# Two-layer network: convolution, attention and gated feed-forward over 512 tokens

A Trainium2 kernel in Tile, and a series of changes to it. Each change is traced through the code, then its result is given.

The kernel computes two layers built from convolution, memory attention, token attention, spatial gating and feed-forward over 512 tokens held as eight [128, 512] tiles `x`. Most fp32 products are formed by `mm3` from a high and a low part, so most weights are loaded by DMA into `wraw`, split on ScalarE and VectorE into `whi` and `wlo`, and used by TensorE into `mm` PSUM tiles. Generators yield after each group of matmuls, and `tick` then issues one entry of `back` and any due `later` call, which interleaves the vector work with the matmuls. Activations, operands and results share the 34 slots of tag `op`; a slot passes on only after the last access to its tile. The framework sets the semaphores, and inside `tc.manual_schedule()` the instructions keep the order of the code.

## The inputs

The reference program's inputs, by name, type and shape:

~~~text
x: float32 [1, 512, 1024]
mem: float32 [1, 256, 1024]
g_mix: float32 [2, 1024]
w_in_a: float32 [1, 1024, 1792]
b_glu: float32 [1, 1536]
w_dw_a: float32 [1, 31, 768]
b_dw_a: float32 [1, 768]
ln_g: float32 [1, 768]
ln_b: float32 [1, 768]
g_kv: float32 [1024]
w_kvf: float32 [1024, 1548]
b_f: float32 [12]
w_in_b: float32 [1, 1024, 1024]
g_mem: float32 [1024]
w_mem_kv: float32 [2, 1024, 512]
w_out: float32 [2, 1024, 1024]
g_ffn: float32 [2, 1024]
w_up: float32 [2, 1024, 5632]
w_dw_f: float32 [2, 3, 5632]
b_dw_f: float32 [2, 5632]
w_down: float32 [2, 2816, 1024]
g_final: float32 [1024]
w_in_2: float32 [2, 1024, 2816]
w_out_2: float32 [2, 1024, 1024]
pre_g_2: float32 [2, 1024]
post_g_2: float32 [2, 1024]
ln_a_g_2: float32 [2, 512]
ln_a_b_2: float32 [2, 512]
spatial_w_2: float32 [2, 8, 128, 128]
spatial_b_2: float32 [2, 8, 128]
q_norm_g_2: float32 [2, 64]
k_norm_g_2: float32 [2, 64]
~~~

## The kernel

This version passes the check below. Parts that the changes do not touch are left out, as marked.

~~~python
from collections import deque
from contextlib import ExitStack
import concourse.bass as bass
import concourse.tile as tile
from concourse import mybir
from concourse._compat import with_exitstack
F32 = mybir.dt.float32
F32R = mybir.dt.float32r
I32 = mybir.dt.int32
AF = mybir.ActivationFunctionType
ALU = mybir.AluOpType
AX = mybir.AxisListType
ENG = mybir.EngineType
S = 512
D = 1024
KD = 8
MEM = 256
DFF = 2816
NP = DFF // 128
CH = 768
TAPS = 31
STEPS = 6
TAP0 = 4 * STEPS
NT = TAPS - TAP0
VW = S + 32
VAW = 256 + 12
RMS_EPS = 1e-6
LN_EPS = 1e-5
GROUPS = [list(range(0, 6)), list(range(6, 12)), list(range(12, 17)), list(range(17, 22))]
def ffn_steps():
    steps, todo = [], []
    for g, pairs in enumerate(GROUPS):
        for n, i in enumerate(pairs):
            steps.append(("pair", i))
            if n >= 1:
                steps += todo[:3]
                todo = todo[3:]
        steps += todo
        todo = [("down", g, m) for m in range(8)]
    return steps + todo
def weight_plan():
    plan = []
    def add(*names, cols=1024):
        plan.extend((n, cols) for n in names)
    for i in range(3):
        add(f"ga.{i}", f"gg.{i}")
    add("mk0.0", "mk0.1", "mv0.0", "mv0.1", "qm0.0", "qm0.1")
    for i in range(3, 6):
        add(f"ga.{i}", f"gg.{i}")
    add(*[f"cd.{i}" for i in range(6)], cols=128 * STEPS)
    add("mk1.0", "mk1.1", "o0.0", "o0.1", "mv1.0", "mv1.1")
    for l in range(2):
        if l == 1:
            add("qm1.0", "qm1.1")
            add(*[f"q.{t}" for t in range(6)])
            add("va.0", "va.1", cols=3 * VAW)
            add("va.2", cols=2 * VAW)
            add("vb.0", "vb.1")
            add(*[f"k.{t}" for t in range(6)])
            add("vc.0", "vc.1")
        add(*[f"o{l}.{m}" for m in range(0 if l else 2, 8)])
        for st in ffn_steps():
            if st[0] == "pair":
                add(f"ug{l}.{st[1]}", f"uv{l}.{st[1]}")
            else:
                add(f"dn{l}.{st[1]}.{st[2]}", cols=128 * len(GROUPS[st[1]]))
    for l in range(2):
        add(f"bk{l}")
        add(*[f"bq{l}.{t}" for t in range(4)])
        add(*[f"bw{l}.{c}" for c in range(4)])
        add(f"bv{l}", f"bh{l}.0", f"bh{l}.1", f"bh{l}.2", f"ws{l}", f"bh{l}.3")
        add(*[f"bu{l}.{t}" for t in range(4)])
        add(*[f"bg{l}.{t}" for t in range(4)])
# ... lines 74 to 79 left out
PLAN, OFFS, WTOTAL = weight_plan()
ORDER = [n for n, _ in PLAN]
PCOLS = [
    ("g_mix", 16), ("b_glu", 12), ("w_dw_a", 6 * NT), ("b_dw_a", 6), ("ln_g", 6), ("ln_b", 6),
    ("g_kv", 8), ("b_f", 1), ("fq", 3), ("fk", 3), ("g_mem", 8), ("g_ffn", 16), ("w_dw_f", 2 * 44 * 3), ("b_dw_f", 88),
    ("g_final", 8), ("pre_g", 16), ("post_g", 16), ("qn", 2), ("kn", 2), ("onehot", 12), ("sel", 2),
    ("lng2", 8), ("lnb2", 8),
# ... lines 87 to 91 left out
PTOTAL = _at
OPB = 34
YB = 16
FOXS = (3,)
WRAW = 3
WLO = 3
WHI = 4
THB = 4
GF = 2
WARM = 16
VB = 3
SUBS = 4
@with_exitstack
def two_blocks_kernel(ctx: ExitStack, tc: tile.TileContext, xT, memT, wflat, params, ident_d, mask_d,
                      rope, sbrow, pgrow, out):
    nc = tc.nc
    V, A, G, T = nc.vector, nc.scalar, nc.gpsimd, nc.tensor
    gp = ctx.enter_context(tc.tile_pool(name="gp", bufs=1))
    pp = ctx.enter_context(tc.tile_pool(name="pp", bufs=1, space=bass.MemoryType.PSUM))
    def op(dt=F32R, n="op"):
        return gp.tile([128, 512], dt, tag="op", name=n, bufs=OPB)
    def ps(tag, bufs):
        return pp.tile([128, 512], F32, tag=tag, name=tag, bufs=bufs)
    def ps_mm():
        return ps("mm", 4)
    def ps_s():
        return ps("s", 2)
    def ps_t():
        return ps("t", 2)
    def small(shape, n, bufs=4):
        return gp.tile(shape, F32, tag=n, name=n, bufs=bufs)
    prm = gp.tile([128, PTOTAL], F32, name="prm")
    gmix = gp.tile([128, 16], F32, name="gmix")
    ident = gp.tile([128, 128], F32, name="ident")
    identr = gp.tile([128, 128], F32R, name="identr")
    maskr = gp.tile([128, 128], F32R, name="maskr")
    mraw = op(F32, "mraw")[:, :128]
    ones = gp.tile([128, 128], F32, name="ones")
    onesr = gp.tile([128, 128], F32R, name="onesr")
    gfp = gp.tile([128, 8], F32, name="gfp")
    qg8 = gp.tile([128, 2], F32, name="qg8")
    x = [gp.tile([128, S], F32, name=f"x{k}") for k in range(KD)]
    def P(name, i=0, w=1):
        if name == "g_mix":
            return gmix[:, i:i + w]
        o = POFF[name][0] + i
        return prm[:, o:o + w]
    def tt(o, a, b, f):
        V.tensor_tensor(out=o, in0=a, in1=b, op=f)
    def stt(o, a, s, b, f0, f1):
        V.scalar_tensor_tensor(out=o, in0=a, scalar=s, in1=b, op0=f0, op1=f1)
    def ts(o, a, s1, f0, s2=None, f1=None):
        if f1 is None:
            V.tensor_scalar(out=o, in0=a, scalar1=s1, scalar2=None, op0=f0)
        else:
            V.tensor_scalar(out=o, in0=a, scalar1=s1, scalar2=s2, op0=f0, op1=f1)
    def act(o, a, f, **k):
        A.activation(out=o, in_=a, func=f, **k)
    def f32(ap):
        return ap.bitcast(F32)
    def mm(o, l, r, start, stop):
        T.matmul(out=o, lhsT=l, rhs=r, start=start, stop=stop)
    def mm3(o, lh, ll, rh, rl, start, stop):
        mm(o, lh, rh, start, False)
        mm(o, lh, rl, False, False)
        mm(o, ll, rh, False, stop)
    clock = [0]
    delayed = []
    back = deque()
    def later(n, fn):
        delayed.append((clock[0] + n, fn))
    def tick():
        clock[0] += 1
        while delayed and min(d[0] for d in delayed) <= clock[0]:
            i = min(range(len(delayed)), key=lambda j: delayed[j][0])
            delayed.pop(i)[1]()
        if back:
            back.popleft()()
    def flush():
        while delayed:
            i = min(range(len(delayed)), key=lambda j: delayed[j][0])
            delayed.pop(i)[1]()
    def drain():
        while back or delayed:
            tick()
    def run(gen, n=None):
        for _ in gen:
            tick()
            if n is not None:
                n -= 1
                if n == 0:
                    return False
        return True
    def chain(gens):
        for g in gens:
            yield from g
    def split(src, hi, lo, n=0):
        A.copy(hi, src)
        if n:
            later(n, lambda: tt(lo, src, f32(hi), ALU.subtract))
        else:
            tt(lo, src, f32(hi), ALU.subtract)
# ... lines 194 to 201 left out
    def wdma_to(i):
        while wat["dma"] <= min(i, len(ORDER) - 1):
            n = wat["dma"]
            off, c = OFFS[ORDER[n]]
            raws[n] = gp.tile([128, 1024], F32, tag="wraw", name="wraw", bufs=WRAW)
            nc.sync.dma_start(out=raws[n][:, :c], in_=wflat[off:off + 128 * c].rearrange("(p c) -> p c", p=128))
            wat["dma"] += 1
    def wsplit_to(i):
        while wat["split"] <= min(i, len(ORDER) - 1):
            n = wat["split"]
            wdma_to(n)
            if ORDER[n][:2] in ("cd", "ws"):
                return
            c = OFFS[ORDER[n]][1]
            raw = raws.pop(n)
            hi = gp.tile([128, 1024], F32R, tag="whi", name="whi", bufs=WHI)
            lo = gp.tile([128, 1024], F32R, tag="wlo", name="wlo", bufs=WLO)
            split(raw[:, :c], hi[:, :c], lo[:, :c])
            parts[n] = hi, lo
            wat["split"] += 1
            wdma_to(n + 2)
# ... lines 223 to 226 left out
        wat["split"] += 1
        return raws.pop(i)
    def weights(name):
        i = ORDER.index(name)
        wsplit_to(i)
        return i, parts.pop(i)
    def mt(name, ops, evac, ks=None, ahead=2):
        i, (hi, lo) = weights(name)
        o = ps_mm()
        n = len(ops)
        w = ops[0][0].shape[-1]
        for e, k in enumerate(ks or range(n)):
            c = slice(k * 128, (k + 1) * 128)
            mm3(o[:, :w], hi[:, c], lo[:, c], ops[k][0], ops[k][1], e == 0, e == n - 1)
            if e == 1:
                wsplit_to(i + ahead)
            yield
        evac(o)
    def mts(names, ops, evacs):
        ws = []
        for n in names:
            i, w = weights(n)
            ws.append(w)
        os = [ps_mm() for _ in names]
        for k in range(KD):
            c = slice(k * 128, (k + 1) * 128)
            for (hi, lo), o in zip(ws, os):
                mm3(o, hi[:, c], lo[:, c], ops[k][0], ops[k][1], k == 0, k == KD - 1)
            yield
        wsplit_to(i + 2)
        for e, o in zip(evacs, os):
            e(o)
    def token_major(names, ops, width, per, evac, ahead=2):
        nb = ops[0][0].shape[-1] // 128
        os = [ps_mm() for _ in range(nb)]
        for c, n in enumerate(names):
            i, (hi, lo) = weights(n)
            for kk in range(min(per, KD - c * per)):
                k = c * per + kk
                w = slice(kk * width, (kk + 1) * width)
                for t in range(nb):
                    b = slice(t * 128, (t + 1) * 128)
                    mm3(os[t][:, :width], ops[k][0][:, b], ops[k][1][:, b], hi[:, w], lo[:, w],
                        k == 0, k == KD - 1)
                    if kk == 0 and t == 1:
                        wsplit_to(i + ahead)
                    yield
        for t in range(nb):
            evac(t, os[t])
    def token_blocks(names, ops, width, per, evac):
        ws = []
        for n in names:
            i, w = weights(n)
            ws.append(w)
        for t in range(ops[0][0].shape[-1] // 128):
            o = ps_mm()
            b = slice(t * 128, (t + 1) * 128)
            for k in range(KD):
                hi, lo = ws[k // per]
                w = slice(k % per * width, (k % per + 1) * width)
                mm3(o[:, :width], ops[k][0][:, b], ops[k][1][:, b], hi[:, w], lo[:, w], k == 0, k == KD - 1)
                if k % 2:
                    yield
# ... lines 290 to 292 left out
    def colsum(srcs, rhs, w=1):
        nb = srcs[0].shape[-1] // 128
        o = ps_t()
        ov = o[:, :nb * len(srcs) * w].rearrange("p (b s w) -> p b s w", b=nb, w=w)
        for s, src in enumerate(srcs):
            for b in range(nb):
                mm(ov[:, b, s, :], src[:, b * 128:(b + 1) * 128], rhs, True, True)
        return ov
    def rsqrt(o, v):
        n = v.shape[-1]
        i = gp.tile([128, 40], I32, tag="rsi", name="rsi", bufs=1)[:, :n]
        t = gp.tile([128, 40], F32, tag="rst", name="rst", bufs=1)[:, :n]
        ts(i, v.bitcast(I32), 1, ALU.logical_shift_right)
        ts(o.bitcast(I32), i, -1.0, ALU.mult, float(0x5F3759DF), ALU.add)
        for _ in range(3):
            tt(t, o, o, ALU.mult)
            stt(t, t, -0.5, v, ALU.mult, ALU.mult)
            stt(o, t, 1.5, o, ALU.add, ALU.mult)
    def spread_a(r, w=128):
        nb = r.shape[1]
        R = gp.tile([128, 4, 128], F32, tag="spread", name="spread", bufs=1)
        V.tensor_copy(R[:, :nb, :].rearrange("p b (g w) -> p b g w", w=w),
                      r.unsqueeze(3).to_broadcast([128, nb, 128 // w, w]))
        return R, nb
    def spread_b(Rn, dst):
        R, nb = Rn
        o = ps_t()
        for b in range(nb):
            T.transpose(out=o[:, b * 128:(b + 1) * 128], in_=R[:, b, :], identity=ident)
        A.copy(dst, o[:, :nb * 128])
    def rb_tile():
        return gp.tile([128, S], F32, tag="rb", name="rb", bufs=1)
    class Sq:
        def __init__(self, n=S, tag="ss"):
            self.ss = gp.tile([128, n], F32, tag=tag, name=tag, bufs=1)
            self.n = n
            self.first = True
        def add(self, src, n=0, **k):
            if self.first:
                act(self.ss, src, AF.Square, **k)
                self.first = False
                return
            q = gp.tile([128, S], F32, tag="sq", name="sq", bufs=2)[:, :self.n]
            act(q, src, AF.Square, **k)
            if n:
                later(n, lambda: tt(self.ss, self.ss, q, ALU.add))
            else:
                tt(self.ss, self.ss, q, ALU.add)
    class Norm:
        def __init__(self, sq, d=D, eps=RMS_EPS):
            self.sq, self.d, self.eps = sq, d, eps
        def a(self):
# ... lines 345 to 351 left out
        def b(self, dst=None):
            self.rb = rb_tile() if dst is None else dst
            spread_b(self.R, self.rb)
    def feed(k, gname, gi, sq=None, h=None, n=0):
        h = h or (op(), op())
        split_scaled(x[k], P(gname, gi + k), h[0], h[1], n)
        if sq is not None:
            sq.add(x[k], n)
        return h
    def residual(hs, sq, gname, gi):
        def done(m, o):
            tt(x[m], x[m], o, ALU.add)
            hs.append(feed(m, gname, gi, sq, None, 1))
        return done
    HALVES = ((slice(0, 64), slice(64, 128)), (slice(64, 128), slice(0, 64)))
    def stack_hi(src, tiles, dup):
        for hh, (r, o) in enumerate(HALVES):
            t = tiles[2 * hh] if dup else tiles[hh]
            A.copy(t[r], src[r])
            if dup:
                A.copy(t[o], src[r])
    def stack_lo(src, tiles, dup):
        for hh, (r, o) in enumerate(HALVES):
            if dup:
                h, l = tiles[2 * hh], tiles[2 * hh + 1]
                tt(l[r], src[r], f32(h[r]), ALU.subtract)
                A.copy(l[o], f32(l[r]))
            else:
                t = tiles[hh]
                tt(t[o], src[r], f32(t[r]), ALU.subtract)
    class Pair:
# ... lines 383 to 404 left out
        def exps(self, hh, i):
            nk = self.nks[i]
            p = self.wp.tile([128, nk], F32, tag=f"p{i}", name=f"p{i}", bufs=3)
            self.p[hh][i] = p
            c = 4 * hh + i
            act(p, self.s[:, :nk], AF.Exp, bias=self.nm, scale=self.scale(hh, i) if self.scale else 1.0,
                accum_out=self.sums[:, c:c + 1])
        def first(self, j):
            return next(i for i, nk in enumerate(self.nks) if nk > j * 128)
        def turn(self, hh, j):
# ... lines 415 to 419 left out
        def turn_out(self, hh, j):
            w = (4 - self.first(j)) * 128
            th = self.wp.tile([128, S], F32, tag="th", name="th", bufs=THB)[:, :w]
# ... lines 423 to 438 left out
        def sums_b(self):
            self.rb = self.wp.tile([128, S], F32, tag="arb", name="arb", bufs=1)
            spread_b(self.R, self.rb)
        def finish(self):
            on = self.wp.tile([128, S], F32, tag="on", name="on", bufs=1)
            tt(on, self.o, self.rb, ALU.mult)
            self.sink(on)
    def attention(pairs, fill):
        for n in range(len(pairs) + 1):
            a = pairs[n] if n < len(pairs) else None
            b = pairs[n - 1] if n else None
            if a:
                a.begin()
            for g in range(8):
                hh, i = divmod(g, 4)
                if not a and g > b.nj:
                    break
                turn = b and g < b.nj
                if a:
                    a.scores(hh, i)
                if turn:
                    b.turn(0, g)
                    b.turn(1, g)
                if b and 0 < g <= b.nj:
                    b.product(g - 1)
                if a:
                    a.maxima(hh, i)
                if turn:
                    b.turn_out(0, g)
                    b.turn_out(1, g)
                if a:
                    a.exps(hh, i)
                if b and g == 0:
                    b.sums_a()
                if b and g == 1:
                    b.sums_b()
                fill(n, g)
                if b and g == b.nj:
                    b.finish()
    def mem_attention(wp, qs, ks, vs, outs, qd_tile):
        pairs = []
        for t in range(2):
            def value(j, t=t):
                c = slice(j * 256 + t * 128, j * 256 + (t + 1) * 128)
                return vs[:, c]
            def sink(on, t=t):
                outs[t] = (op(), op())
                split(on, outs[t][0], outs[t][1], 1)
            p = Pair(wp, [256] * 4, value, False, sink)
            def prep(p=p, t=t):
                qd = [qd_tile() for _ in range(4)]
                stack_hi(qs[t], qd, True)
                stack_lo(qs[t], qd, True)
                p.terms = [[(qd[2 * hh + a], ks[t][:, hh * 256:(hh + 1) * 256]) for a in range(2)]
                           for hh in range(2)]
# ... lines 494 to 497 left out
    wp0 = ln0.enter_context(tc.tile_pool(name="l0", bufs=1, reuse_waits="tile"))
    dp = ln0.enter_context(tc.tile_pool(name="dram", bufs=1, space=bass.MemoryType.DRAM))
    part = ExitStack()
    wp = part.enter_context(tc.tile_pool(name="l0a", bufs=1, reuse_waits="tile"))
# ... lines 502 to 513 left out
    for c in range(4):
# ... lines 515 to 517 left out
        mem_raw.append(m)
    sq = Sq()
    norm = Norm(sq)
    m_sq = Sq(MEM, "ss2")
    m_norm = Norm(m_sq)
    mem_ops = []
    mrb = wp0.tile([128, MEM], F32, name="mrb")
    def mem_feed(c):
        hi, lo = op(), op()
        for a in range(2):
            cs = slice(a * MEM, (a + 1) * MEM)
            m_sq.add(mem_raw[c][:, cs])
            split_scaled(mem_raw[c][:, cs], P("g_mem", 2 * c + a), hi[:, cs], lo[:, cs])
            mem_ops.append((hi[:, cs], lo[:, cs]))
    vc = []
    vs = op(F32, "vs")
    parked = []
    raws4 = {}
    def load(i):
        raws4[i] = wp0.tile([128, 4, VW - 4], F32, tag="vr", name="vr", bufs=3)
        for r in range(4):
            nc.gpsimd.dma_start(out=raws4[i][32 * r:32 * r + 32, :, :],
                                in_=parked[i].rearrange("(g c) n -> c g n", g=4)[:, :, r:r + VW - 4])
    def conv(i):
        w = raw_weights(f"cd.{i}")
        o = ps_mm()
        for t in range(STEPS):
            for g in range(4):
                c = (t * 4 + g) * 32
                mm(o[32 * g:32 * g + 32, :], w[:, c:c + 32], raws4[i][:, g, 4 * t:4 * t + S],
                   t == 0, t == STEPS - 1)
            yield
        tt(vc[i], o, vc[i], ALU.add)
        if i == 0:
            back.extend([centre_c, centre_a, centre_b, lambda: centred(0)])
            back.extend([lambda j=j: centred(j) for j in range(1, 6)])
        elif i < 5:
            back.append(lambda: moments(i))
    def last_taps(i, v):
        y = op(F32, "vc")
        vc.append(y)
        def tap(n):
            src, w = v[:, TAP0 + n:TAP0 + n + S], P("w_dw_a", i * NT + n)
            if n == 0:
                act(y, src, AF.Identity, scale=w, bias=P("b_dw_a", i))
            else:
                stt(y, src, w, y, ALU.mult, ALU.add)
        back.extend([lambda n=n: tap(n) for n in range(NT)])
    centre = {}
    vq = Sq()
    def centre_c():
        centre["c"] = colsum([vc[0]], ones[:, 0:1])[:, :, 0, 0]
    def centre_a():
        mu = small([128, 4], "mu")
        ts(mu, centre["c"], 1.0 / 128, ALU.mult)
        centre["R"] = spread_a(mu.unsqueeze(2))
    def centre_b():
        centre["b"] = op(F32, "mub")
        spread_b(centre["R"], centre["b"])
    def centred(i):
        tt(vc[i], vc[i], centre["b"], ALU.subtract)
        if i == 0:
            moments(0)
    def moments(i):
        vq.add(vc[i])
        if i:
            tt(vs, vs if i > 1 else vc[0], vc[i], ALU.add)
    def gated(i, oa, og):
        v = wp0.tile([128, VW], F32, tag="v", name="v", bufs=VB)
        V.memset(v[:, :30], 0.0)
        V.memset(v[:, S + 30:], 0.0)
        g = wp0.tile([128, S], F32, tag="gg", name="gg", bufs=1)
# ... lines 590 to 593 left out
        d = dp.tile([128, VW], F32, tag="vd", name="vd", bufs=6)
# ... lines 595 to 600 left out
    with tc.manual_schedule():
# ... lines 602 to 617 left out
        for m, k in order + [(1, KD - 1)]:
# ... lines 619 to 622 left out
            if m == 0:
                if k + 3 < KD:
                    h.append(feed(k + 3, "g_mix", 0))
                if k > 2:
                    for _ in range(2):
                        if done < KD:
                            sq.add(x[done])
                            done += 1
        V.memset(ones, 1.0)
        A.copy(identr, ident)
        A.copy(maskr, mraw)
        A.copy(onesr, ones)
        tt(gfp, P("g_final", 0, 8), P("pre_g", 0, 8), ALU.mult)
        ts(qg8, P("qn", 0, 2), 0.125, ALU.mult)
        wsplit_to(3)
    pause = [lambda: None] * 5
    back.extend(pause[:4])
    back.append(norm.a)
    back.extend(pause)
    back.append(norm.b)
    back.append(lambda: gated(0, *hold))
    back.extend([lambda c=c: mem_feed(c) for c in range(4)])
    back.extend(pause + pause[:3])
    back.append(m_norm.a)
    back.extend(pause)
    back.append(lambda: m_norm.b(mrb))
    def gate(i):
        pair = []
        yield from mt(f"ga.{i}", h, pair.append)
        yield from mt(f"gg.{i}", h, pair.append)
        gated(i, *pair)
    with tc.manual_schedule():
        run(gate(1))
        run(gate(2))
    memk = [[], []]
    memv = [op(F32, "memv") for _ in range(2)]
    def mem_key(l):
        def evac(o):
            kf = wp0.tile([128, MEM], F32, tag="mkf", name="mkf", bufs=2)
            tt(kf, o[:, :MEM], mrb, ALU.mult)
            kt = op()
            memk[l].append(kt)
            t = [kt[:, :MEM], kt[:, MEM:]]
            later(28 * l, lambda: stack_hi(kf, t, False))
            later(28 * l + 1, lambda: stack_lo(kf, t, False))
        return evac
    def mem_value(l, ahead=2):
        def evac(t, o):
            cs = slice(t * 256, (t + 1) * 256)
            act(memv[l][:, cs], o[:, :256], AF.Copy, scale=m_norm.r[:, t:t + 1])
        return token_major([f"mv{l}.{c}" for c in range(2)], mem_ops, 256, 4, evac, ahead)
    def queries(to, alloc, nm):
        def evac(o):
            q = alloc()
            stt(q, o, 0.125, nm.rb, ALU.mult, ALU.mult)
            to.append(q)
        return evac
    qs = []
    to_q = queries(qs, lambda: wp0.tile([128, S], F32, tag="qm", name="qm", bufs=2), norm)
    for t in range(2):
        run(mt(f"mk0.{t}", mem_ops, mem_key(0)))
    run(mem_value(0))
    for t in range(2):
        run(mt(f"qm0.{t}", h, to_q))
    memo = [None, None]
    pairs = mem_attention(wp, qs, memk[0], memv[0], memo, lambda: op(n="qd"))
    pairs[0].prep()
    gates = chain([gate(i) for i in range(3, 6)])
    def fill(n, s):
        if n == 0 and s == 4:
            pairs[1].prep()
        run(gates, GF)
    attention(pairs, fill)
    run(gates)
    with tc.manual_schedule():
        for i in range(6):
            if 1 <= i < 4:
                load(i + 2)
            if i == 5:
                drain()
                first = ORDER.index("mk1.0")
                back.extend([lambda: wsplit_to(first), lambda: wsplit_to(first + 1)])
                act(small([128, 1], "ov"), ones[:, :1], AF.Silu)
            run(conv(i))
        moments(5)
        keys = chain([mt(f"mk1.{t}", mem_ops, mem_key(1), None, 0) for t in range(2)])
        run(keys, 8)
        c = colsum([vs, vq.ss], ones[:, 0:1])[:, :, :, 0]
        dm, var, r = (small([128, 4], n) for n in ("mu", "var", "rs4"))
        ts(dm, c[:, :, 0], 1.0 / CH, ALU.mult)
        R = spread_a(dm.unsqueeze(2))
        ts(var, c[:, :, 1], 1.0 / CH, ALU.mult)
        m2 = small([128, 4], "m2", 1)
        tt(m2, dm, dm, ALU.mult)
        tt(var, var, m2, ALU.subtract)
        ts(var, var, 0.0, ALU.max, LN_EPS, ALU.add)
        rsqrt(r, var)
        dmb = op(F32, "dmb")
        spread_b(R, dmb)
        R = spread_a(r.unsqueeze(2))
        for i in range(SUBS):
            G.tensor_tensor(out=vc[i], in0=vc[i], in1=dmb, op=ALU.subtract)
        wsplit_to(first + 3)
        run(keys, 8)
        lnb = rb_tile()
        spread_b(R, lnb)
        mixed = list(memo)
        hs, sq = [], Sq()
        done = residual(hs, sq, "g_ffn", 0)
        gen = mts(["o0.0", "o0.1"], mixed, [lambda o, m=m: done(m, o) for m in range(2)])
        def normed(i):
            if i >= SUBS:
                tt(vc[i], vc[i], dmb, ALU.subtract)
            stt(vc[i], vc[i], P("ln_g", i), lnb, ALU.mult, ALU.mult)
            act(vc[i], vc[i], AF.Silu, bias=P("ln_b", i))
            hl = op(), op()
            A.copy(hl[0], vc[i])
            mixed.append(hl)
        def normed_lo(i):
            hl = mixed[2 + i]
            tt(hl[1], vc[i], f32(hl[0]), ALU.subtract)
        wsplit_to(first + 4)
        normed(0)
        run(keys)
        run(gen, 2)
        mem1 = mem_value(1, 0)
        for i, n in enumerate((3, 3, 2, 4, 3, 1)):
            if i < 5:
                normed(i + 1)
            normed_lo(i)
            run(mem1, n)
            if i == 2:
                wsplit_to(first + 5)
            run(gen, 1)
        run(mem1)
    run(gen)
    part.close()
    ln0.close()
    def ffn(l, h, sq, done):
        with tc.tile_pool(name=f"ffn{l}", bufs=1, reuse_waits="tile") as wp:
            norm = Norm(sq)
            ops = {}
            ys = {}
            def half(i, hf, o):
                wn = ("ug", "uv")[hf]
                w = POFF["w_dw_f"][0] + (l * 44 + hf * NP + i) * 3
                u = wp.tile([128, S], F32, tag=wn, name=wn, bufs=2)
                y = wp.tile([128, S], F32, tag="y" + wn, name="y" + wn, bufs=2)
                tt(u, o, norm.rb, ALU.mult)
                act(y, u, AF.Copy, scale=prm[:, w + 2:w + 3])
                ys[i, hf] = y
                def taps():
                    stt(y[:, 1:], u[:, :S - 1], prm[:, w + 1:w + 2], y[:, 1:], ALU.mult, ALU.add)
                    stt(y[:, 2:], u[:, :S - 2], prm[:, w:w + 1], y[:, 2:], ALU.mult, ALU.add)
                    if hf == 0:
                        act(y, y, AF.Silu, bias=P("b_dw_f", l * 44 + i))
                        return
                    stt(y, y, P("b_dw_f", l * 44 + NP + i), ys[i, 0], ALU.add, ALU.mult)
                    ops[i] = [wp.tile([128, S], F32R, tag="yop", name="yop", bufs=YB) for _ in range(2)]
                    split(y, ops[i][0], ops[i][1], 1)
                later(2, taps)
            for step in ffn_steps():
                if step[0] == "down":
                    g, m = step[1:]
                    last = g == len(GROUPS) - 1
                    if last and m == 0:
                        flush()
                    run(mt(f"dn{l}.{g}.{m}", [ops[i] for i in GROUPS[g]],
                           lambda o: done(m, o) if last else tt(x[m], x[m], o, ALU.add)))
                    continue
                i = step[1]
                gate = mt(f"ug{l}.{i}", h, lambda o: half(i, 0, o))
                val = mt(f"uv{l}.{i}", h, lambda o: half(i, 1, o))
                if i == 0:
                    hold = []
                    run(mt(f"ug{l}.{i}", h, hold.append))
                    flush()
                    norm.a()
                    run(val, 4)
                    norm.b()
                    half(i, 0, hold[0])
                else:
                    run(gate)
                run(val)
    for m in range(2, 8):
        run(mt(f"o0.{m}", mixed, lambda o: done(m, o)))
    h, sq1 = [], Sq()
    ffn(0, hs, sq, residual(h, sq1, "g_mix", 8))
    with tc.tile_pool(name="l1", bufs=1, reuse_waits="tile") as wp:
        norm = Norm(sq1)
        qs, hold = [], []
        to_q = queries(qs, lambda: wp.tile([128, S], F32, tag="qm", name="qm", bufs=2), norm)
        run(mt("qm1.0", h, hold.append))
        flush()
        norm.a()
        gen = mt("qm1.1", h, to_q)
        run(gen, 5)
        norm.b()
        to_q(hold[0])
        run(gen)
        Q = []
        to_Q = queries(Q, lambda: op(F32, "qf"), norm)
# ... lines 825 to 829 left out
        def qd_tile():
            return wp.tile([128, S], F32R, tag="qd", name="qd", bufs=6)
# ... lines 832 to 834 left out
        def fill(n, s):
            if n == 0 and s == 4:
                pairs[1].prep()
            run(qgen, 2)
# ... lines 839 to 841 left out
        y = wp.tile([128, S], F32, tag="th", name="fy", bufs=THB)
        e = wp.tile([128, S], F32, tag="th", name="fe", bufs=THB)
        u = wp.tile([128, S], F32, tag="th", name="fu", bufs=THB)
        cum = wp.tile([128, S], F32, tag="th", name="fc", bufs=THB)
        ch = wp.tile([128, S], F32R, tag="p3", name="ch", bufs=3)
        st = wp.tile([128, S], F32, name="st")
        kx = [wp.tile([128, S], F32R, name=f"kx{i}") for i in range(4)]
        fr = gp.tile([128, 4, 128], F32, tag="spread", name="spread", bufs=1)
        V.memset(fr, 0.0)
        def gates():
            o = ps_t()
            for b in range(4):
# ... lines 854 to 876 left out
        def value(c):
            def evac(t, o):
                if t % 2 == 0:
                    val[c][t // 2] = op(F32, "val")
                cs = slice((t % 2) * 256, (t % 2) * 256 + 256)
                act(val[c][t // 2][:, cs], o[:, :256], AF.Copy, scale=norm.r[:, t:t + 1])
                if c == 0:
                    ts(fr[:, t, :].rearrange("p (g w) -> p g w", w=16)[:, :, :12],
                       o[:, 256:VAW].unsqueeze(1).to_broadcast([128, 8, 12]), norm.r[:, t:t + 1], ALU.mult)
# ... lines 886 to 892 left out
        K = []
        def key(o):
            kf = wp.tile([128, S], F32, tag="qm", name="kf", bufs=2)
# ... lines 896 to 902 left out
        def fox(p):
            def value(j):
                c = (j % 2) * 256 + (p % 2) * 128
                return val[p // 2][j // 2][:, c:c + 128]
            def sink(on):
                mixed.append((op(), op()))
                split(on, *mixed[-1], 1)
            pair = Pair(wp, [128, 256, 384, 512], value, True, sink)
            def prep():
                ks = [wp.tile([128, S], F32R, tag="ks", name="ks", bufs=4) for _ in range(2)]
                kr = kx[2 * (p % 2):2 * (p % 2) + 2]
                stack_hi(K[p], ks, False)
                yield
                stack_lo(K[p], ks, False)
                for hh, (r, o) in enumerate(HALVES):
                    A.copy(kr[hh][r], f32(ks[hh][r]))
                yield
                yield
                yield
                qd = [qd_tile() for _ in range(4)]
                stack_hi(Q[p], qd, True)
                yield
                for hh, (r, o) in enumerate(HALVES):
                    l = qd[2 * hh + 1]
                    tt(l[r], Q[p][r], f32(qd[2 * hh][r]), ALU.subtract)
                    G.tensor_scalar(out=l[o], in0=st[o], scalar1=P("onehot", 2 * p + hh)[o], scalar2=1.0,
                                    op0=ALU.mult, op1=ALU.mult)
                yield
                pair.terms = [[(qd[2 * hh], ks[hh]), (qd[2 * hh + 1], kr[hh])] for hh in range(2)]
# ... lines 932 to 941 left out
        def fill(n, s):
            p = n + 1
            if s == 0 and p < 6:
                nexts[p] = pairs[p].prep()
            if run(kgen, 2 if s in FOXS and n < 5 else 1):
                if n >= 5 and len(outk) < 6:
                    outk.append(next(ogen))
                tick()
            if p in nexts:
                next(nexts[p], None)
# ... lines 952 to 965 left out
    class NormTwo:
# ... lines 967 to 982 left out
        def b(self):
            self.rb = rb_tile()
            spread_b(self.R, self.rb)
            self.R = spread_a(self.rf.unsqueeze(2))
        def c(self):
            self.rbf = wp.tile([128, S], F32, name="rbf")
            spread_b(self.R, self.rbf)
    for l in range(2):
        with tc.tile_pool(name=f"b{l}", bufs=1, reuse_waits="tile") as wp:
            def work(tag, bufs=1, dt=F32):
                return wp.tile([128, S], dt, tag=tag, name=tag, bufs=bufs)
            cos, sin = work("cos"), work("sin")
            sbt = wp.tile([128, 4, 128], F32, name="sbt")
# ... lines 996 to 1003 left out
                def s0():
                    d["sw"] = work("sw", 2)
                    V.stream_shuffle(out=d["sw"], in_=qg, mask=[(j + 16) % 32 for j in range(32)])
                def s1():
                    tt(qg, qg, cos, ALU.mult)
                    tt(d["sw"], d["sw"], sin, ALU.mult)
# ... lines 1010 to 1014 left out
                def s3():
                    stack_lo(qg, d["t"], dup)
# ... lines 1017 to 1065 left out
            def key_scale():
                R = spread_a(fac[:, :, 0:2], 64)
                f = work("sw", 2)
                def s1():
                    spread_b(R, f)
                def s2():
                    tt(kraw[0], kraw[0], f, ALU.mult)
# ... lines 1073 to 1077 left out
            def gate_value(t, o):
                v = wp.tile([128, S], F32, tag=f"p{t}", name="va", bufs=3)
# ... lines 1080 to 1086 left out
            def gate_scale():
                ts(rv4, mv4[:, :, 1], RMS_EPS, ALU.add)
                rsqrt(rs4, rv4)
            def gate_norm(t):
                ts(va[t], va[t], mv4[:, t, 0:1], ALU.subtract, rs4[:, t:t + 1], ALU.mult)
# ... lines 1092 to 1149 left out
            def gate_u(t):
                def evac(o):
                    u = work("u")
                    tt(u, o, norm.rb, ALU.mult)
                    tt(z[t], z[t], u, ALU.mult)
                return evac
            def gate_a(t):
                def evac(o):
                    g = work(f"g{t}") if t > 1 else work(("cos", "sin")[t])
                    tt(g, o, norm.rb, ALU.mult)
                    ga.append(g)
# ... lines 1161 to 1168 left out
                def value(j):
                    cs = slice(j * 128, (j + 1) * 128)
                    return vv[0][:, cs]
# ... lines 1172 to 1184 left out
            def fill(n, s):
                if run(jobs, 2):
                    tick()
                if n == 4 and s < 4:
                    if s == 0:
                        run(jobs)
                    finish_a(s)
# ... lines 1192 to 1195 left out
            if l == 0:
                sq, sq1 = Sq(), Sq()
                og, h = [], []
                def out_tile(m):
                    def evac(o):
                        g = op(F32, "og")
                        sq.add(o, 1)
                        act(g, o, AF.Copy, scale=P("post_g", m))
                        og.append(g)
                    return evac
                for m in range(8):
                    run(mt(f"bo0.{m}", ops, out_tile(m), kin))
                flush()
                post = Norm(sq)
                post.a()
                post.b()
                def update(k):
                    tt(og[k], og[k], post.rb, ALU.mult)
                    tt(x[k], x[k], og[k], ALU.add)
                    h.append((op(), op()))
                    act(h[k][0], x[k], AF.Copy, scale=P("pre_g", 8 + k))
                def update_lo(k):
                    stt(h[k][1], x[k], P("pre_g", 8 + k), f32(h[k][0]), ALU.mult, ALU.subtract)
                    sq1.add(x[k])
                continue
            pg = [op(F32, "pg") for _ in range(2)]
            for hf in range(2):
                nc.sync.dma_start(out=pg[hf], in_=pgrow[:, hf * 512:(hf + 1) * 512])
            xt = [op(F32, "xt") for _ in range(8)]
            for t in range(4):
                for hf in range(2):
                    o = ps_t()
                    for k in range(4):
                        T.transpose(out=o[:, k * 128:(k + 1) * 128], in_=x[4 * hf + k][:, t * 128:(t + 1) * 128],
                                    identity=ident)
                    A.copy(xt[2 * t + hf], o)
            og = [[None] * 2 for _ in range(4)]
            osq = small([128, 8], "osq", 1)
            def out_half(hf, t, o):
                c = 2 * t + hf
                j = gp.tile([128, S], F32, tag="sq", name="sq", bufs=2)
                act(j, o, AF.Square, accum_out=osq[:, c:c + 1])
                og[t][hf] = op(F32, "og")
                tt(og[t][hf], o, pg[hf], ALU.mult)
            def out_rows(t):
                v, r = small([128, 1], "ov"), small([128, 1], "or")
                tt(v, osq[:, 2 * t:2 * t + 1], osq[:, 2 * t + 1:2 * t + 2], ALU.add)
                ts(v, v, 1.0 / D, ALU.mult, RMS_EPS, ALU.add)
                rsqrt(r, v)
                for hf in range(2):
                    g = og[t][hf]
                    stt(g, g, r, xt[2 * t + hf], ALU.mult, ALU.add)
                    nc.sync.dma_start(out=out[t * 128:(t + 1) * 128, hf * 512:(hf + 1) * 512], in_=g)
            ops = [ops[k] for k in kin]
            run(token_major([f"bo1.{c}" for c in range(4)], ops, 512, 2, lambda t, o: out_half(0, t, o)))
            ws = []
            for c in range(4):
                i = ORDER.index(f"bo1.{4 + c}")
                if i in parts:
                    hi, lo = parts.pop(i)
                    ws += [(hi[:, k * 512:(k + 1) * 512], lo[:, k * 512:(k + 1) * 512]) for k in range(2)]
                    continue
                wdma_to(i)
                raw = raws.pop(i)
                wdma_to(i + 2)
                for kk in range(2):
                    hl = op(), op()
                    split(raw[:, kk * 512:(kk + 1) * 512], hl[0], hl[1])
                    ws.append(hl)
            for t in range(4):
                b = slice(t * 128, (t + 1) * 128)
                o = ps_mm()
                for k in range(KD):
                    mm3(o, ops[k][0][:, b], ops[k][1][:, b], ws[k][0], ws[k][1], k == 0, k == KD - 1)
                out_half(1, t, o)
                out_rows(t)
def _layout(inputs):
    import numpy as np
    a = {k: np.asarray(v) for k, v in inputs.items()}
    def ktile(w):
        k, m = w.shape
        return w.reshape(k // 128, 128, m).transpose(1, 0, 2).reshape(128, -1)
    c = {}
    wm = a["w_mem_kv"]
    for l in range(2):
        for t in range(2):
            c[f"mk{l}.{t}"] = ktile(wm[l][:, t * 128:(t + 1) * 128])
            c[f"mv{l}.{t}"] = ktile(wm[l][t * 512:(t + 1) * 512, 256:])
    wa = a["w_in_a"][0]
    for i in range(6):
        c[f"ga.{i}"] = ktile(wa[:, i * 128:(i + 1) * 128])
        c[f"gg.{i}"] = ktile(wa[:, CH + i * 128:CH + (i + 1) * 128])
    wd = a["w_dw_a"][0, :TAP0].reshape(STEPS, 4, 6, 4, 32)
    diag = np.arange(32)
# ... lines 1290 to 1345 left out
    def cols(v):
        return v.reshape(-1, 128).T
# ... lines 1348 to 1354 left out
    p["b_f"] = np.tile(np.concatenate([a["b_f"], np.zeros(4, f)]), 8)[:, None]
    p["fq"] = np.tile(np.repeat(np.array([[1, 0, 0], [1, 0, 0], [0, 1, 0], [0, 0, 1]], f), 16, axis=0), (2, 1))
    p["fk"] = np.tile(np.repeat(np.array([[0, -1, 0], [0, 0, -1], [1, 0, 0], [1, 0, 0]], f), 16, axis=0), (2, 1))
# ... lines 1358 to 1380 left out
def kernel(**inputs):
# ... lines 1382 to 1388 left out
    for name, v in _layout(inputs).items():
        v = _np.ascontiguousarray(v)
        arrays[f"in_{name}_dram"] = v
        args.append(nc.dram_tensor(f"in_{name}_dram", v.shape, _mybir.dt.from_np(v.dtype), kind="ExternalInput").ap())
    args.append(nc.dram_tensor("out_0_dram", (S, D), _mybir.dt.float32, kind="ExternalOutput").ap())
# ... lines 1394 to 1398 left out
~~~

## The check

Each version is built for the chip and then run in the instruction-level simulator with its race detector on. The run must end, and the outputs must be finite and agree with the reference within bounds. A version can fail by a data race (a PSUM bank conflict among them), a semaphore race, a deadlock, NaN or inf, wrong values, a read of memory that it has not written, or a refusal by the build. The simulator fills memory that was never written with NaN and refuses most reads of bytes that still belong to an earlier tile. Tile gives a tile its slot at its first write; tiles of one tag take their slots in the order in which the code first writes them, while other ready work may be reordered; a deadlock over slots is found when the kernel is built.

## Change 1, to the kernel above

~~~diff
--- before.py
+++ after.py
@@ -100,7 +100,7 @@
 GF = 2
 WARM = 16
 VB = 3
-SUBS = 4
+TAIL = (6, 8, 3)
 @with_exitstack
 def two_blocks_kernel(ctx: ExitStack, tc: tile.TileContext, xT, memT, wflat, params, ident_d, mask_d,
                       rope, sbrow, pgrow, out):
@@ -663,8 +663,8 @@
             kt = op()
             memk[l].append(kt)
             t = [kt[:, :MEM], kt[:, MEM:]]
-            later(28 * l, lambda: stack_hi(kf, t, False))
-            later(28 * l + 1, lambda: stack_lo(kf, t, False))
+            stack_hi(kf, t, False)
+            later(1, lambda: stack_lo(kf, t, False))
         return evac
     def mem_value(l, ahead=2):
         def evac(t, o):
@@ -706,7 +706,7 @@
             run(conv(i))
         moments(5)
         keys = chain([mt(f"mk1.{t}", mem_ops, mem_key(1), None, 0) for t in range(2)])
-        run(keys, 8)
+        run(keys, TAIL[0])
         c = colsum([vs, vq.ss], ones[:, 0:1])[:, :, :, 0]
         dm, var, r = (small([128, 4], n) for n in ("mu", "var", "rs4"))
         ts(dm, c[:, :, 0], 1.0 / CH, ALU.mult)
@@ -717,13 +717,12 @@
         tt(var, var, m2, ALU.subtract)
         ts(var, var, 0.0, ALU.max, LN_EPS, ALU.add)
         rsqrt(r, var)
+        run(keys, 8 - TAIL[0])
         dmb = op(F32, "dmb")
         spread_b(R, dmb)
         R = spread_a(r.unsqueeze(2))
-        for i in range(SUBS):
-            G.tensor_tensor(out=vc[i], in0=vc[i], in1=dmb, op=ALU.subtract)
-        wsplit_to(first + 3)
-        run(keys, 8)
+        wsplit_to(first + 2)
+        run(keys, TAIL[1])
         lnb = rb_tile()
         spread_b(R, lnb)
         mixed = list(memo)
@@ -731,8 +730,7 @@
         done = residual(hs, sq, "g_ffn", 0)
         gen = mts(["o0.0", "o0.1"], mixed, [lambda o, m=m: done(m, o) for m in range(2)])
         def normed(i):
-            if i >= SUBS:
-                tt(vc[i], vc[i], dmb, ALU.subtract)
+            tt(vc[i], vc[i], dmb, ALU.subtract)
             stt(vc[i], vc[i], P("ln_g", i), lnb, ALU.mult, ALU.mult)
             act(vc[i], vc[i], AF.Silu, bias=P("ln_b", i))
             hl = op(), op()
@@ -741,18 +739,16 @@
         def normed_lo(i):
             hl = mixed[2 + i]
             tt(hl[1], vc[i], f32(hl[0]), ALU.subtract)
-        wsplit_to(first + 4)
         normed(0)
         run(keys)
+        wsplit_to(first + 3)
         run(gen, 2)
         mem1 = mem_value(1, 0)
-        for i, n in enumerate((3, 3, 2, 4, 3, 1)):
+        for i in range(6):
             if i < 5:
                 normed(i + 1)
             normed_lo(i)
-            run(mem1, n)
-            if i == 2:
-                wsplit_to(first + 5)
+            run(mem1, TAIL[2])
             run(gen, 1)
         run(mem1)
     run(gen)
~~~

The change reorders the first block's tail: all six `vc` subtractions now run on VectorE inside `normed`, `stack_hi` for `mk1` runs at evacuation, and the key and `mem1` steps and weight splits are regrouped. Two things are to be checked: whether each `wlo` slot's last reader is issued before the split that reuses it, and whether the `op` ring has a free slot at each earlier `kt` write.

`back` splits `mk1.0` and `mk1.1` during `conv(5)`, and `wsplit_to(first + 2)` gives `o0.0` the third `wlo` slot. By then 6 + 2 steps of `keys` have issued all of `mk1.0`, and `run(keys, TAIL[1])` issues the eight steps of `mk1.1`. `wsplit_to(first + 3)` puts `o0.1` into the slot of `mk1.0`; the first step of `mem1` puts `mv1.0` into that of `mk1.1`. `mv1.1` is split at the ninth step of `mem1`, behind all eight of `mv1.0`. `o0.0` and `o0.1` keep their slots through the 2 + 6 steps of `gen`, so each reuse follows its last reader.

When `mk1.0` is evacuated, `op` holds 8 tiles of `mem_ops`, 4 of `memo`, 6 of `vc` and `dmb`; `kt` makes 20. The second `kt` and the first high part of `normed` make 22. While `o0.7` accumulates, 16 of `mixed`, 14 of `hs`, two `kt` and `memv[1]` make 33 of 34.

Step `k = 2 + i` of `gen` comes after `normed(i)`, which subtracts `dmb` before its `stt`, and after `normed_lo(i)`.

Verdict: it passes the check.

Result: the version passed the check.

## Change 2, to the kernel above

~~~diff
--- before.py
+++ after.py
@@ -644,7 +644,7 @@
     back.extend([lambda c=c: mem_feed(c) for c in range(4)])
     back.extend(pause + pause[:3])
     back.append(m_norm.a)
-    back.extend(pause)
+    back.extend(pause + pause[:2])
     back.append(lambda: m_norm.b(mrb))
     def gate(i):
         pair = []
~~~

The change adds two empty steps to the `back` queue before the step that calls `m_norm.b(mrb)`. Two things are to be checked: whether `m_norm.b` still writes `mrb` before the `mk0.0` evacuation in `mem_key` reads it, and whether the single `spread` slot still holds the tile from `m_norm.a` when `spread_b` reads it.

Counted from `back.extend(pause[:4])`, `norm.a` is entry 5, `norm.b` 11, `gated(0, *hold)` 12, the four `mem_feed` calls 13 to 16 and `m_norm.a` 25. With seven empty entries after it, `m_norm.b(mrb)` moves from 31 to 33. Later additions go to the end of the queue. `run(gate(1))` and `run(gate(2))` give 16 ticks each, so entry 33 is issued at the first tick of `mk0.0`. `mt` calls `evac(o)` only after its eighth yield, tick 40, so `mrb` is written seven ticks before `tt(kf, o[:, :MEM], mrb, ALU.mult)` is issued.

`m_norm.R` keeps a reference to the one `spread` tile, and that slot passes on only after the transposes of `spread_b` have read it. The entries between 25 and 33 are all `lambda: None`. The next user stands in `attention`, where `sums_a` calls `spread_a`, and `attention` is called after all of `mk0`, `mv0` and `qm0`.

`m_norm.b` is given `mrb`, so it takes no `rb` tile from `norm`. Up to 21 taps stand behind entry 33 and are issued by tick 54; `gates` starts after tick 80, so their `v` tiles are read before `gated(3)` can reuse a slot.

Verdict: it passes the check.

Result: the version passed the check.

## Change 3, on top of change 2

~~~diff
--- before.py
+++ after.py
@@ -532,6 +532,7 @@
     vc = []
     vs = op(F32, "vs")
     parked = []
+    taps = deque()
     raws4 = {}
     def load(i):
         raws4[i] = wp0.tile([128, 4, VW - 4], F32, tag="vr", name="vr", bufs=3)
@@ -562,7 +563,7 @@
                 act(y, src, AF.Identity, scale=w, bias=P("b_dw_a", i))
             else:
                 stt(y, src, w, y, ALU.mult, ALU.add)
-        back.extend([lambda n=n: tap(n) for n in range(NT)])
+        taps.extend([lambda n=n: tap(n) for n in range(NT)])
     centre = {}
     vq = Sq()
     def centre_c():
@@ -691,9 +692,15 @@
     def fill(n, s):
         if n == 0 and s == 4:
             pairs[1].prep()
+        if taps:
+            taps.popleft()()
         run(gates, GF)
     attention(pairs, fill)
-    run(gates)
+    for _ in gates:
+        if taps:
+            taps.popleft()()
+        tick()
+    back.extend(taps)
     with tc.manual_schedule():
         for i in range(6):
             if 1 <= i < 4:
~~~

The change collects the last convolution taps in their own deque `taps`, issues one per `fill` call and per remaining gate step, and moves the leftovers to `back`. Two things are to be checked: whether all taps reading a `v` tile are issued before `gated` writes the tile that reuses its slot, and whether every tap of `vc[i]` precedes `conv(i)`'s addition into it.

Each of the six groups puts `NT` = 7 taps into `taps`, in group order, and `v` has `VB` = 3 slots. `attention` calls `fill` 8 + 8 + 3 = 19 times; each call issues one tap and then two steps of `gates`. A gate has 16 steps, so `gated(3)` runs when step 17 is asked for, in call 9, with nine taps issued; group 0 needed 7. `gated(4)` runs in call 17 with 17 issued; groups 0 and 1 needed 14. Steps 39 to 48 come from the new loop, one tap each, so `gated(5)` runs with 29 issued against 21. Every `v` slot is reused after its last tap.

Of 42 taps 13 remain: six of group 4 and seven of group 5, and `back.extend(taps)` queues them before the first `conv`. The six ticks of `conv(0)` issue all of group 4. Group 5 takes the six ticks of `conv(1)` and one of `conv(2)`, and `drain()` also stands before `conv(5)`. Groups 0 to 3 were finished earlier, so each addition into `vc[i]` finds its taps done. `centred(5)` is queued by `conv(0)` behind all 13, so tap 0 cannot overwrite a centred tile.

Verdict: it passes the check.

Result: the version passed the check.

## Change 4, on top of change 3

~~~diff
--- before.py
+++ after.py
@@ -555,9 +555,10 @@
         elif i < 5:
             back.append(lambda: moments(i))
     def last_taps(i, v):
-        y = op(F32, "vc")
-        vc.append(y)
         def tap(n):
+            if n == 0:
+                vc.append(op(F32, "vc"))
+            y = vc[i]
             src, w = v[:, TAP0 + n:TAP0 + n + S], P("w_dw_a", i * NT + n)
             if n == 0:
                 act(y, src, AF.Identity, scale=w, bias=P("b_dw_a", i))
~~~

The change moves the creation of each `vc` tile from `last_taps` into its first tap, with later taps finding it as `vc[i]`. Two things are to be checked: whether every use of `vc[i]` is reached only after tap 0 of group `i` has appended it, and whether the `op` ring has a slot free at each tap 0.

`taps` is first in, first out and is filled in group order, so tap 0 of group `i` is number 7i + 1 and its `append` creates index `i`; taps 1 to 6 of the group find it there. Numbers 1, 8 and 15 fall in `fill` calls 1, 8 and 15, and 22 and 29 in the loop over the rest of `gates`, before any `conv`. Number 36 is the seventh entry of `back.extend(taps)`, issued at the first tick of `conv(1)`. The entries that `conv(0)` queues, up to `centred(5)`, stand behind it, and `conv(5)` runs after `drain()`. No use meets a missing index.

A slot is claimed at the first write, which is the same `act` at tap 0 in both forms, so the sequence of claims on `op` is unchanged. At number 8 the ring holds 16 tiles of `h`, 8 of `mem_ops`, one `memk`, one `memv`, the second pair's four `qd` and two `vc`: 32 of 34. At number 29 it holds at most 16 + 8, four of `memo` and five `vc`: 33. By number 36 `h` is no longer read. Each tap 0 finds a slot.

Verdict: it passes the check.

Result: the version passed the check.

## Change 5, to the kernel above

~~~diff
--- before.py
+++ after.py
@@ -1235,13 +1235,18 @@
                 c = 2 * t + hf
                 j = gp.tile([128, S], F32, tag="sq", name="sq", bufs=2)
                 act(j, o, AF.Square, accum_out=osq[:, c:c + 1])
-                og[t][hf] = op(F32, "og")
+                og[t][hf] = work("sw", 2) if hf else op(F32, "og")
                 tt(og[t][hf], o, pg[hf], ALU.mult)
             def out_rows(t):
-                v, r = small([128, 1], "ov"), small([128, 1], "or")
-                tt(v, osq[:, 2 * t:2 * t + 1], osq[:, 2 * t + 1:2 * t + 2], ALU.add)
-                ts(v, v, 1.0 / D, ALU.mult, RMS_EPS, ALU.add)
-                rsqrt(r, v)
+                r, q = small([128, 1], "or"), small([128, 1], "oq")
+                v = osq[:, 2 * t + 1:2 * t + 2]
+                ts(v, v, 1.0 / D, ALU.mult, osq[:, 2 * t:2 * t + 1], ALU.add)
+                i = small([128, 1], "ov").bitcast(I32)
+                ts(i, v.bitcast(I32), 1, ALU.logical_shift_right)
+                ts(r.bitcast(I32), i, -1.0, ALU.mult, float(0x5F3759DF), ALU.add)
+                for c in (3.0, 12.0, 768.0):
+                    ts(q, r, r, ALU.mult, v, ALU.mult)
+                    ts(r, q, c, ALU.subtract, r, ALU.mult)
                 for hf in range(2):
                     g = og[t][hf]
                     stt(g, g, r, xt[2 * t + hf], ALU.mult, ALU.add)
~~~

The change replaces the `rsqrt` call in `out_rows` with an inline iteration using constants 3, 12 and 768, and keeps the second-half `og` tiles in tag `sw`. Two things are to be checked: whether `r` and `v` carry the scale and epsilon that `pg` and `osq` supply, and whether each `sw` slot's store is issued before a later `og` tile reuses it.

`pg` comes from `pgrow` by DMA and is not changed afterwards. `out_half` leaves in each `osq` column a raw sum of 512 squares. The new `out_rows` sets `v` to `osq[:, 2 * t + 1]` times `1.0 / D` plus `osq[:, 2 * t]`, so the first half enters without `1.0 / D` and `RMS_EPS` enters nowhere. For halves of equal mean square m, `v` is 512m + 0.5m where m is due.

The rounds then multiply. `(q - 3) r` is -2 times a Newton step; with q four times larger, `(q - 12) r` gives 16; with q 256 times larger, `(q - 768) r` gives -8192. So `r` is -8192/sqrt(512.5m), about -362 times 1/sqrt(m). The wrong `v` is computed first, but both faults meet in `stt(g, g, r, xt[2 * t + hf], ALU.mult, ALU.add)`, and nothing in `pg` cancels them.

The `sw` tile of row block `t` is written in `out_half(1, t, o)` and its store is issued in `out_rows(t)` directly after. With two slots, block `t + 2` claims that slot behind this store. The slots are in order; the branch is added about -362 times too large.

Verdict: it gives wrong values.

Result: the version gave wrong values.

~~~text
output 0 (1, 512, 1024): relative error 2.090e+02 (under 2e-2 is asked for); farthest at (0, 65, 672): -1752.7879638671875 for 7.633321285247803
~~~

## Change 6, on top of change 3

~~~diff
--- before.py
+++ after.py
@@ -555,9 +555,10 @@
         elif i < 5:
             back.append(lambda: moments(i))
     def last_taps(i, v):
-        y = op(F32, "vc")
-        vc.append(y)
         def tap(n):
+            if n == 0:
+                vc.append(op(F32, "vc"))
+            y = vc[i]
             src, w = v[:, TAP0 + n:TAP0 + n + S], P("w_dw_a", i * NT + n)
             if n == 0:
                 act(y, src, AF.Identity, scale=w, bias=P("b_dw_a", i))
@@ -1228,7 +1229,8 @@
             pg = [op(F32, "pg") for _ in range(2)]
             for hf in range(2):
                 nc.sync.dma_start(out=pg[hf], in_=pgrow[:, hf * 512:(hf + 1) * 512])
-            xt = [op(F32, "xt") for _ in range(8)]
+                ts(pg[hf], pg[hf], -1.0 / 8192, ALU.mult)
+            xt = [work(f"p{i % 4}", 3) for i in range(8)]
             for t in range(4):
                 for hf in range(2):
                     o = ps_t()
@@ -1242,13 +1244,18 @@
                 c = 2 * t + hf
                 j = gp.tile([128, S], F32, tag="sq", name="sq", bufs=2)
                 act(j, o, AF.Square, accum_out=osq[:, c:c + 1])
-                og[t][hf] = op(F32, "og")
+                og[t][hf] = work("sw", 2) if hf else op(F32, "og")
                 tt(og[t][hf], o, pg[hf], ALU.mult)
             def out_rows(t):
-                v, r = small([128, 1], "ov"), small([128, 1], "or")
-                tt(v, osq[:, 2 * t:2 * t + 1], osq[:, 2 * t + 1:2 * t + 2], ALU.add)
-                ts(v, v, 1.0 / D, ALU.mult, RMS_EPS, ALU.add)
-                rsqrt(r, v)
+                r, q = small([128, 1], "or"), small([128, 1], "oq")
+                v = osq[:, 2 * t + 1:2 * t + 2]
+                ts(v, v, 1.0 / D, ALU.mult, osq[:, 2 * t:2 * t + 1], ALU.add)
+                i = small([128, 1], "ov").bitcast(I32)
+                ts(i, v.bitcast(I32), 1, ALU.logical_shift_right)
+                ts(r.bitcast(I32), i, -1.0, ALU.mult, float(0x5F3759DF), ALU.add)
+                for c in (3.0, 12.0, 768.0):
+                    ts(q, r, r, ALU.mult, v, ALU.mult)
+                    ts(r, q, c, ALU.subtract, r, ALU.mult)
                 for hf in range(2):
                     g = og[t][hf]
                     stt(g, g, r, xt[2 * t + hf], ALU.mult, ALU.add)
@@ -1270,12 +1277,15 @@
                     split(raw[:, kk * 512:(kk + 1) * 512], hl[0], hl[1])
                     ws.append(hl)
             for t in range(4):
-                b = slice(t * 128, (t + 1) * 128)
-                o = ps_mm()
-                for k in range(KD):
-                    mm3(o, ops[k][0][:, b], ops[k][1][:, b], ws[k][0], ws[k][1], k == 0, k == KD - 1)
-                out_half(1, t, o)
-                out_rows(t)
+                ts(osq[:, 2 * t:2 * t + 1], osq[:, 2 * t:2 * t + 1], 1.0 / D, ALU.mult, RMS_EPS, ALU.add)
+            with tc.manual_schedule():
+                for t in range(4):
+                    b = slice(t * 128, (t + 1) * 128)
+                    o = ps_mm()
+                    for k in range(KD):
+                        mm3(o, ops[k][0][:, b], ops[k][1][:, b], ws[k][0], ws[k][1], k == 0, k == KD - 1)
+                    out_half(1, t, o)
+                    out_rows(t)
 def _layout(inputs):
     import numpy as np
     a = {k: np.asarray(v) for k, v in inputs.items()}
~~~

The change creates `vc` at the first tap, moves `xt` and half of `og` to work tags, rescales `pg` and `osq` for an inline inverse square root, and schedules the last loop manually. Two things are to be checked: whether `p0` to `p3` have free slots for `xt`, and whether the iteration's accumulated factor cancels the -1/8192 in `pg`.

The eight `xt` tiles take `p0` to `p3` twice in turn, two per tag, and each tag has three slots in the block's pool. Beside them `gate_value` keeps at most one `va` per tag, and the exponentials of `attention` are used up before its last `b.finish()`. `A.copy(xt[2 * t + hf], o)` writes them in the order of creation, so a slot is there each time.

The new lines scale `osq[:, 2 * t]` by `1.0 / D` and add `RMS_EPS` before the loop, so `v` is the mean square of the row plus epsilon. `(q - 3) r` is -2 times a Newton step; q is then four times larger and `(q - 12) r` gives 16; q is then 256 times larger and `(q - 768) r` gives -8192. `pg` carries -1/8192, and the product is exactly 1.

The manual order holds `ops` and `ws` until row block 3. At the start of the loop `op` contains 16 tiles of `ops`, `pg[1]`, four first-half `og` and eight of `ws` from `bo1.6` and `bo1.7`: 29 of 34. Second-half `og` tiles alternate over two `sw` slots, each stored in its own `out_rows(t)` before reuse.

Verdict: it passes the check.

Result: the version passed the check.

## Change 7, on top of change 3

~~~diff
--- before.py
+++ after.py
@@ -555,9 +555,10 @@
         elif i < 5:
             back.append(lambda: moments(i))
     def last_taps(i, v):
-        y = op(F32, "vc")
-        vc.append(y)
         def tap(n):
+            if n == 0:
+                vc.append(op(F32, "vc"))
+            y = vc[i]
             src, w = v[:, TAP0 + n:TAP0 + n + S], P("w_dw_a", i * NT + n)
             if n == 0:
                 act(y, src, AF.Identity, scale=w, bias=P("b_dw_a", i))
@@ -1228,6 +1229,7 @@
             pg = [op(F32, "pg") for _ in range(2)]
             for hf in range(2):
                 nc.sync.dma_start(out=pg[hf], in_=pgrow[:, hf * 512:(hf + 1) * 512])
+                ts(pg[hf], pg[hf], -1.0 / 8192, ALU.mult)
             xt = [op(F32, "xt") for _ in range(8)]
             for t in range(4):
                 for hf in range(2):
@@ -1242,13 +1244,18 @@
                 c = 2 * t + hf
                 j = gp.tile([128, S], F32, tag="sq", name="sq", bufs=2)
                 act(j, o, AF.Square, accum_out=osq[:, c:c + 1])
-                og[t][hf] = op(F32, "og")
+                og[t][hf] = work("sw", 2) if hf else op(F32, "og")
                 tt(og[t][hf], o, pg[hf], ALU.mult)
             def out_rows(t):
-                v, r = small([128, 1], "ov"), small([128, 1], "or")
-                tt(v, osq[:, 2 * t:2 * t + 1], osq[:, 2 * t + 1:2 * t + 2], ALU.add)
-                ts(v, v, 1.0 / D, ALU.mult, RMS_EPS, ALU.add)
-                rsqrt(r, v)
+                r, q = small([128, 1], "or"), small([128, 1], "oq")
+                v = osq[:, 2 * t + 1:2 * t + 2]
+                ts(v, v, 1.0 / D, ALU.mult, osq[:, 2 * t:2 * t + 1], ALU.add)
+                i = small([128, 1], "ov").bitcast(I32)
+                ts(i, v.bitcast(I32), 1, ALU.logical_shift_right)
+                ts(r.bitcast(I32), i, -1.0, ALU.mult, float(0x5F3759DF), ALU.add)
+                for c in (3.0, 12.0, 768.0):
+                    ts(q, r, r, ALU.mult, v, ALU.mult)
+                    ts(r, q, c, ALU.subtract, r, ALU.mult)
                 for hf in range(2):
                     g = og[t][hf]
                     stt(g, g, r, xt[2 * t + hf], ALU.mult, ALU.add)
@@ -1270,12 +1277,15 @@
                     split(raw[:, kk * 512:(kk + 1) * 512], hl[0], hl[1])
                     ws.append(hl)
             for t in range(4):
-                b = slice(t * 128, (t + 1) * 128)
-                o = ps_mm()
-                for k in range(KD):
-                    mm3(o, ops[k][0][:, b], ops[k][1][:, b], ws[k][0], ws[k][1], k == 0, k == KD - 1)
-                out_half(1, t, o)
-                out_rows(t)
+                ts(osq[:, 2 * t:2 * t + 1], osq[:, 2 * t:2 * t + 1], 1.0 / D, ALU.mult, RMS_EPS, ALU.add)
+            with tc.manual_schedule():
+                for t in range(4):
+                    b = slice(t * 128, (t + 1) * 128)
+                    o = ps_mm()
+                    for k in range(KD):
+                        mm3(o, ops[k][0][:, b], ops[k][1][:, b], ws[k][0], ws[k][1], k == 0, k == KD - 1)
+                    out_half(1, t, o)
+                    out_rows(t)
 def _layout(inputs):
     import numpy as np
     a = {k: np.asarray(v) for k, v in inputs.items()}
~~~

The change creates `vc` at the first tap, rescales `pg` and `osq` for an inline inverse square root, moves half of `og` to `sw`, and schedules the last loop manually, leaving `xt` in `op`. Two things are to be checked: whether the `op` ring holds `xt`, `ops`, `pg`, `og` and `ws` together, and whether the iteration's factor cancels the -1/8192 in `pg`.

`ops` has eight pairs, 16 tiles of `op`. The eight `xt` tiles wait there for `out_rows`, four first-half `og` tiles likewise, and `pg[1]` waits for `out_half(1, t, o)`: 29 of 34. At `bo1.3` `wsplit_to(i + ahead)` reaches two weights further, so `bo1.6` and `bo1.7` are not in `parts` and take `hl = op(), op()` four times, eight more. The sum is 37.

`ws[4]` and `ws[5]` take four slots and the high part of `ws[6]` the last; the `tt` that writes its low part waits. Under `tc.manual_schedule()` the matmuls go in code order. Block `t = 0` runs `k` up to 5 and stops at `k = 6`, which needs that low part. Blocks 1 to 3 stand behind it and still read every pair of `ops`, `ws[4]` and `ws[5]`. `out_half(1, 0, o)` and `out_rows(0)`, the first readers of `pg[1]`, `og` and `xt` here, wait for the same accumulation. All 34 holders wait for the tile that waits for one of them.

The rounds of `out_rows` contribute -2, 16 and then -8192 in total, which cancels -1/8192, but the circle over slots stops the build first.

Verdict: it deadlocks.

Result: the version deadlocked.

~~~text
DeadlockException: Deadlock detected!
Tile op_13578 (needed by I-13580, InstTensorTensor from kernel.py::140) is waiting for a slot of tag 'op' (without tag= or offset=, a tile's tag is its name) of pool 'gp' (bufs=34); all of that tag's slots are held by og_13555, og_13559, og_13563, og_13567, op_12782, op_12783, op_12997, op_12998, op_13211, op_13212, op_13279, op_13280, op_13309, op_13310, op_13331, op_13332, op_13353, op_13354, op_13362, op_13363, op_13569, op_13570, op_13573, op_13574, op_13577, pg_13367, xt_13372, xt_13373, xt_13374, xt_13375, xt_13376, xt_13377, xt_13378, xt_13379.
If the tiles on a line above must be live at the same time, raise bufs= for their tag or give some of them another tag.
  line 1411, in kernel: with _tile.TileContext(nc) as tc:
~~~
